# A change to a kernel

A Trainium2 kernel in Tile. Each change is traced through the code before it is run; then its result is given, and at the end why.

## The inputs

From the reference program:

~~~python
D_MODEL = 2048
BATCH = 1
SEQ = 512
DEPTH = 2
GRID_W = 64
CTX_LEN = 256
N_EVEN = (DEPTH + 1) // 2
N_ODD = DEPTH // 2
EPS = 1e-6
ROPE_THETA = 10000.0
ROPE_DIM = 64
QBLOCK = 128
POOL_WINDOWS = (2, 4, 8, 16)
POOL_GROUPS = 4
POOL_W = D_MODEL // 4
POOL_GC = POOL_W // POOL_GROUPS
MLA_HEADS = 12
MLA_NOPE = 128
MLA_VDIM = 128
MLA_QK = MLA_NOPE + ROPE_DIM
MLA_W = MLA_HEADS * MLA_VDIM
Q_RANK = D_MODEL // 4
KV_RANK = D_MODEL // 4
M_HEADS = 4
M_DQK = 128
M_DV = 256
M_QK_W = M_HEADS * M_DQK
M_V_W = M_HEADS * M_DV
M_CHUNK = 64
A_HEADS = 16
A_KV_HEADS = 2
A_HD = 64
A_GROUP = A_HEADS // A_KV_HEADS
A_W = A_HEADS * A_HD
A_KV_W = A_KV_HEADS * A_HD
WINDOW = 128
EV_SIZES = (POOL_W, POOL_W, Q_RANK, KV_RANK, ROPE_DIM, MLA_W)
EV_IN = POOL_W + POOL_W + Q_RANK + KV_RANK + ROPE_DIM + MLA_W
OD_SIZES = (M_QK_W, M_QK_W, M_V_W, M_V_W, 4 * M_HEADS, M_V_W, A_W, A_KV_W, A_KV_W, A_W)
OD_IN = 2 * M_QK_W + 3 * M_V_W + 4 * M_HEADS + 2 * A_W + 2 * A_KV_W
def setup_inputs(seed: int = 0) -> dict:
    key = jax.random.key(seed)
    ks = jax.random.split(key, 24)
    nrm = lambda k, shape, s: jax.random.normal(k, shape, F32) * s
    gain = lambda k, shape: 1.0 + 0.02 * jax.random.normal(k, shape, F32)
    f_bias = jnp.linspace(3.0, 6.0, M_HEADS, dtype=F32)
    gate_off = jnp.concatenate([jnp.zeros((M_HEADS,), F32), f_bias, jnp.zeros((M_HEADS,), F32), f_bias])
    return {
        'x': nrm(ks[0], (BATCH, SEQ, D_MODEL), 1.0),
        'c': nrm(ks[1], (BATCH, D_MODEL), 1.0),
        'ctx': nrm(ks[2], (BATCH, CTX_LEN, D_MODEL), 1.0),
        'c_ctx': nrm(ks[3], (D_MODEL,), 1.0),
        'ada_w': nrm(ks[4], (DEPTH, D_MODEL, 3 * D_MODEL), 0.5 * D_MODEL ** -0.5),
        'ada_b': nrm(ks[5], (DEPTH, 3 * D_MODEL), 0.02),
        'norm_w': gain(ks[6], (DEPTH, D_MODEL)),
        'ev_w_in': nrm(ks[7], (N_EVEN, D_MODEL, EV_IN), D_MODEL ** -0.5),
        'ev_q_norm': gain(ks[8], (N_EVEN, Q_RANK)),
        'ev_kv_norm': gain(ks[9], (N_EVEN, KV_RANK)),
        'ev_w_uq': nrm(ks[10], (N_EVEN, Q_RANK, MLA_HEADS * MLA_QK), Q_RANK ** -0.5),
        'ev_w_ukv': nrm(ks[11], (N_EVEN, KV_RANK, MLA_HEADS * (MLA_NOPE + MLA_VDIM)), KV_RANK ** -0.5),
        'ev_w_pool': nrm(ks[12], (N_EVEN, POOL_GROUPS, POOL_GC, POOL_GC), POOL_GC ** -0.5),
        'ev_pool_scale': gain(ks[13], (N_EVEN, POOL_W)),
        'ev_w_out': nrm(ks[14], (N_EVEN, EV_OUT, D_MODEL), EV_OUT ** -0.5),
        'od_w_in': nrm(ks[15], (N_ODD, D_MODEL, OD_IN), D_MODEL ** -0.5),
        'od_gate_b': gate_off + nrm(ks[16], (N_ODD, 4 * M_HEADS), 0.1),
        'od_head_norm': gain(ks[17], (N_ODD, M_V_W)),
        'od_sink': nrm(ks[18], (N_ODD, A_HEADS), 0.5),
        'od_w_out': nrm(ks[19], (N_ODD, OD_OUT, D_MODEL), OD_OUT ** -0.5),
        'final_norm': gain(ks[20], (D_MODEL,)),
    }
def setup_inputs(seed=0):
    import zlib
    import numpy as np
    out = dict(_drawn_inputs(seed))
    spreads = {}
    factors = {'ada_b': 4.112,
     'norm_w': 8.0,
     'ev_q_norm': 8.0,
     'ev_kv_norm': 8.0,
     'ev_w_uq': 4.655,
     'ev_pool_scale': 8.0,
     'od_head_norm': 8.0,
     'od_sink': 8.0,
     'final_norm': 2.873}
    for name, (base, spread) in spreads.items():
        noise = np.random.default_rng([zlib.crc32(name.encode()), seed]).standard_normal(out[name].shape)
        drawn = base * np.exp(spread * noise) if base else spread * noise
        out[name] = jnp.asarray(drawn.astype(out[name].dtype))
    for name, factor in factors.items():
        out[name] = (out[name] * factor).astype(out[name].dtype)
    return out
~~~

## The kernel

This version passes the check below. Parts that the changes do not touch are left out, as marked.

~~~python
import math
from contextlib import ExitStack
import concourse.bass as bass
import concourse.tile as tile
from concourse import mybir
from concourse._compat import with_exitstack
F32 = mybir.dt.float32
F32R = mybir.dt.float32r
AF = mybir.ActivationFunctionType
ALU = mybir.AluOpType
AX = mybir.AxisListType
PSUM = bass.MemoryType.PSUM
DRAM = bass.MemoryType.DRAM
P = 128
NX = 512
NC = 256
NT = 768
D = 2048
KC = 16
# ... lines 20 to 26 left out
C_ID, C_ONE, C_SEL, C_FOLD, C_N = 0, 128, 256, 258, 290
# ... lines 28 to 30 left out
def tile_hybrid_dit(ctx: ExitStack, tc: tile.TileContext, ts: dict, out: bass.AP, dbg=None, upto=99):
    nc = tc.nc
    T, V, S, G, DM = nc.tensor, nc.vector, nc.scalar, nc.gpsimd, nc.sync
# ... lines 34 to 40 left out
        def tile(self, shape, dt, name, tag, bufs=None):
            if tag == "pm" and "pm" not in self.bufs:
                if not self.one:
                    self.turn ^= 1
                tag = f"pm{self.turn}"
            return self.pool.tile(shape, dt, name=name, tag=tag, bufs=self.bufs[tag])
# ... lines 47 to 51 left out
        def tile(self, shape, dt, name, tag):
            return self.pool.tile(shape, dt, name=name, tag=tag, bufs=self.bufs)
    dpool = ctx.enter_context(tc.tile_pool(name="dscr", bufs=1, space=DRAM))
    cqd = [dpool.tile([P, NT], F32, name=f"cqd{i}") for i in range(4)]
    agd = [dpool.tile([P, NT], F32, name=f"agd{i}") for i in range(12)]
    zd = [dpool.tile([P, NT], F32, name=f"zd{i}") for i in range(16)]
    x1d = [dpool.tile([P, NX], F32, name=f"x1d{i}") for i in range(16)]
    akd = [dpool.tile([P, NT], F32, name=f"akd{i}") for i in range(2)]
# ... lines 60 to 64 left out
    st = cst.tile([P, KC, 32], F32, name="st")
    cc = cst.tile([P, 32], F32, name="cc")
    DM.dma_start(cc, ts["cc"])
    V.memset(st, 0.0)
    S.activation(st[:, :, 0], cc[:, 0:16], AF.Silu)
    S.activation(st[:, :, 1], cc[:, 16:32], AF.Silu)
    vec = cst.tile([P, V_N], F32, name="vec")
    DM.dma_start(vec, ts["vec"])
    con = cst.tile([P, C_N], F32, name="con")
    DM.dma_start(con, ts["con"])
# ... lines 75 to 77 left out
    fold = con[:, C_FOLD : C_FOLD + 32]
    av = [None] * 24
    wp = opool(ctx, "wp")
    tiny = opool(ctx, "tiny")
# ... lines 82 to 84 left out
    def load_w(src, n=1024, w=256, low=V):
        raw = wp.tile([P, 1024], F32, name="wraw", tag="wraw", bufs=3)
        DM.dma_start(raw[:, :n], src)
# ... lines 88 to 90 left out
            wh = wp.tile([P, 512], F32R, name="wh", tag="wh", bufs=4)
# ... lines 92 to 95 left out
    def ada_place(u, pb, n):
        a = cst.tile([P, 4, 2], F32, name=f"av{u}")
        for b4 in range(4):
            sl = slice(32 * b4, 32 * b4 + 32)
            ab = vec[sl, V_AB + 8 * u : V_AB + 8 * u + 8].rearrange("p (b v) -> p b v", v=2)
            V.tensor_tensor(a[sl, :, :n], pb[:, :n, b4::4].rearrange("p v b -> p b v"), ab[:, :, :n], op=ALU.add)
        av[u] = a
    def ada_steps(u, pp, tp, nb=3, nt=2):
        pa = pp.tile([P, 512], F32, name=f"pa{u}", tag="pm")
        for q in range(4):
            at = []
            for i in range(2):
                at.append(tp.tile([P, 2, 512], F32, name=f"at{u}_{q}_{i}", tag="ada", bufs=nb))
                DM.dma_start(at[i], ts["ada"][u, 2 * q + i].rearrange("p (k w) -> p k w", w=512))
            for qd in range(4):
                T.matmul(pa[32 * qd : 32 * qd + 32, :], st[:, 4 * q + qd, :], at[qd // 2][:, qd % 2, :],
                         start=q == 0, stop=q == 3, skip_group_check=True)
            if q == 3:
                tr = tp.tile([P, 16, 32], F32, name=f"ga{u}", tag="ga", bufs=1)
                V.transpose(tr.rearrange("p b r -> p (b r)"), pa)
                yield
                pb = pp.tile([32, 2, 16], F32, name=f"pb{u}", tag="pm")
# ... lines 118 to 123 stand in the diff
        for kc in range(16):
            at = tp.tile([P, 512], F32, name=f"at{u}_{kc}", tag="ada", bufs=nb)
# ... lines 126 to 138 stand in the diff
            tr = tp.tile([P, 512], F32, name="atr", tag=ttag, bufs=tbufs)
            V.transpose(tr, acc[v])
            V.tensor_reduce(red[:, v, :], tr.rearrange("p (b r) -> p b r", r=32), axis=AX.X, op=ALU.add)
            yield
        def finish():
            n = len(acc)
            pb = pp.tile([32, 2, 16], F32, name=f"pb{u}", tag="pm")
            T.matmul(pb[:, :n, :], fold, red[:, :n, :], start=True, stop=True)
            ada_place(u, pb, n)
        return finish
    class Background:
        def __init__(self, units, *args):
            self.it = self.steps(units, args)
        def steps(self, units, args):
            done = None
            for u in units:
                it = ada_vec_steps(u, *args)
                n = 0
                while True:
                    try:
                        next(it)
                    except StopIteration as e:
                        done = e.value
                        break
                    n += 1
                    if n == 16 and done:
                        done()
                    yield
            done()
        def step(self, n=1):
            for _ in range(n):
                next(self.it, None)
        def finish(self):
            for _ in self.it:
                pass
    def rstd_col(ps6, nb, mul=None, bufs=2):
        v1 = tiny.tile([P, 6], F32, name="rs1", tag="rs1", bufs=2)
        V.tensor_scalar(v1[:, :nb], ps6, EPS, None, op0=ALU.add)
        v2 = tiny.tile([P, 6], F32, name="rs2", tag="rs2", bufs=2)
        S.activation(v2[:, :nb], v1[:, :nb], AF.Sqrt)
        v3 = tiny.tile([P, 6], F32, name="rs3", tag="rs3", bufs=2)
        V.reciprocal(v3[:, :nb], v2[:, :nb])
        if mul is not None:
            v4 = tiny.tile([P, 6], F32, name="rs4", tag="rs4", bufs=2)
            V.tensor_scalar(v4[:, :nb], v3[:, :nb], mul, None, op0=ALU.mult)
            v3 = v4
        return v3
    def rows(v3, nb, pp, rb):
        for b0 in range(0, nb, 4):
            n = min(4, nb - b0)
            pb = pp.tile([P, 512], F32, name="prs", tag="pm")
            for b in range(n):
                dg = tiny.tile([P, P], F32, name="dg", tag="dg", bufs=2)
                V.tensor_scalar(dg, ident, v3[:, b0 + b : b0 + b + 1], None, op0=ALU.mult)
                T.matmul(pb[:, b * P : (b + 1) * P], ones, dg, start=b == 0, stop=b == n - 1, skip_group_check=True)
            V.tensor_copy(rb[:, b0 * P : (b0 + n) * P], pb[:, : n * P])
        return rb
    def stat_mm(ps6, sq, nb, d, first=True, last=True):
        col = onesd[d]
        for b in range(nb):
            T.matmul(ps6[:, b : b + 1], sq[:, b * P : (b + 1) * P], col,
                     start=first and b == 0, stop=last and b == nb - 1, skip_group_check=True)
# ... lines 201 to 206 left out
    def h_chunk(j, xt, rb, u0, layer, hh, hl, tp, vs=(0, 1), low=V):
# ... lines 208 to 213 left out
        t = tp.tile([P, PARTS[vs[-1]].stop - n0], F32, name="ht", tag="ht")
# ... lines 215 to 224 left out
    def tmode(px, pc, w, kcs, Hx, Hc, first, last):
        nb = len(px) if px is not None else len(pc)
        for i, kc in enumerate(kcs):
# ... lines 228 to 237 left out
        for i, kc in enumerate(kcs):
# ... lines 239 to 255 left out
        G.tensor_tensor(t2, sw, rope[1], op=ALU.mult)
        V.tensor_tensor(r[:, :NX], t1, t2, op=ALU.add)
    def rtmp(pool, bufs=1):
# ... lines 259 to 262 left out
    def h0_half(name):
        hp = opool(es0, name, side="right")
        for j in range(len(H0), len(H0) + 8):
            H0.append((hp.tile([P, NT], F32R, name=f"h0h{j}"), hp.tile([P, NT], F32R, name=f"h0l{j}")))
    h0_half("hp0")
    pp = ppool(esP, "ppA", px=4, pc=2, pm0=1, pm1=1)
    def new_px(n=1):
        return [pp.tile([P, 512], F32, name="px", tag="px", bufs=4) for _ in range(n)]
    def new_pc():
        return pp.tile([P, 2, 256], F32, name="pc", tag="pc", bufs=2)
# ... lines 273 to 305 left out
    for _ in range(FIRST):
        next(first_unit)
    rb0 = rows(r6, 6, pp, ssq0)
    for _ in first_unit:
# ... lines 310 to 312 left out
    pp.one = True
# ... lines 314 to 322 left out
    with tc.manual_schedule(engines={mybir.EngineType.PE}):
        ht = Ring(sp, 2)
# ... lines 325 to 354 left out
    KH = cp.tile([P, NT], F32R, name="KH")
    KL = cp.tile([P, NT], F32R, name="KL")
    ckv = [(cp.tile([P, NT], F32R, name=f"ckvh{j}"), cp.tile([P, NT], F32R, name=f"ckvl{j}")) for j in range(4)]
    esA = ExitStack()
    ap_ = opool(esA, "phA")
    OX, OC, NP = 8, 8 + NX + 8, 8 + NX + 8 + NC + 8
    def ta(name, n=NT):
        return ap_.tile([P, NP], F32, name=name, tag="ta", bufs=6)[:, :n]
    def c_evac(pairs, ssq):
        res = []
        for px, pc in pairs:
# ... lines 366 to 376 left out
    def c_norm(raw, v3, dst, vcol, tmp, pq, low=V):
# ... lines 378 to 384 left out
    pc = new_pc()
# ... lines 386 to 393 left out
    pp.one = False
    S.copy(kr[:, NX:], pc[:, 0, :])
    split(kr, KH, KL)
    bg = Background(range(8, 14), pp, ap_, 4, "ta", 6)
    def in_group(g, between=(), steps=(1, 1)):
        px, pc = new_px(2), new_pc()
        for kq in range(4):
            w = load_w(win[g, kq])
            bg.step(steps[0])
            tmode(px, [pc[:, b, :] for b in range(2)], w, range(4 * kq, 4 * kq + 4), HX0, HC0, kq == 0, kq == 3)
            bg.step(steps[1])
            if kq < len(between):
                between[kq]()
        return px, pc
    ssq = [ap_.tile([P, NT], F32, name="ssqc", tag="ssqc", bufs=1), 0]
    for g in range(2):
        px, pc = in_group(2 + g, steps=(2, 2))
        for b, r in enumerate(c_evac([(px[b], pc[:, b, :]) for b in range(2)], ssq)):
            G.dma_start(cqd[2 * g + b], r)
    p6 = pp.tile([P, 6], F32, name="cps6", tag="pm")
# ... lines 414 to 417 left out
    def pool_mean(g, px, pc):
        u = ta("pu", NP)
        G.memset(u, 0.0)
        S.copy(u[:, OX : OX + NX], px)
        S.copy(u[:, OC : OC + NC], pc)
        tab = ta("ptab", NP)
        G.dma_start(tab, ts["ptab"][g])
# ... lines 425 to 427 left out
        while n < wdw:
            nxt = ta("psm", NP)
            V.tensor_tensor(nxt[:, : NP - 2 * n + 1], s_[:, : NP - 2 * n + 1], s_[:, n : NP - n + 1], op=ALU.add)
# ... lines 431 to 433 left out
        dd = ta("pdd", NP)
        V.tensor_tensor(dd[:, OX : OX + m], s_[:, OX - hw : OX - hw + m], tab[:, OX : OX + m], op=ALU.mult)
        V.tensor_tensor(dd[:, OX : OX + m], dd[:, OX : OX + m], u[:, OX : OX + m], op=ALU.subtract)
        dh = ap_.tile([P, NP], F32R, name="pdh", tag="pdh", bufs=1)
        dl = ap_.tile([P, NP], F32R, name="pdl", tag="pdl", bufs=1)
        split(dd[:, OX : OX + m], dh[:, OX : OX + m], dl[:, OX : OX + m])
        return dh, dl
    def pool_mix(g, d):
        wpr = ta("wpr", P)
        G.dma_start(wpr, ts["w_pool"][:, g * P : (g + 1) * P])
        wpool = ap_.tile([P, P], F32R, name="wpoolh", tag="wpoolh")
        wpooll = ap_.tile([P, P], F32R, name="wpooll", tag="wpooll")
        split(wpr, wpool, wpooll)
        z = ta("pz")
        for sl, zs_ in ((slice(OX, OX + NX), slice(0, NX)), (slice(OC, OC + NC), slice(NX, NT))):
            qx = pp.tile([P, 512], F32, name="ppx", tag="pm")
            nn = zs_.stop - zs_.start
            for n, (w_, r_) in enumerate(((wpool, d[0]), (wpool, d[1]), (wpooll, d[0]))):
# ... lines 452 to 454 left out
    for pr in range(2):
        px, pc = in_group(4 + 2 * pr, steps=(1, 0))
        ds, zs = [], []
        def mean(b):
            ds.append(pool_mean(2 * pr + b, px[b], pc[:, b, :]))
        def mix(b):
            zs.append(pool_mix(2 * pr + b, ds[b]))
        mean(0)
        qx, qc = in_group(5 + 2 * pr, (lambda: mean(1), lambda: mix(0), lambda: None, lambda: mix(1)), (0, 0))
        for b in range(2):
            t = ta("psg")
            S.activation(t[:, :NX], qx[b], AF.Silu)
            S.activation(t[:, NX:], qc[:, b, :], AF.Silu)
# ... lines 468 to 474 stand in the diff
            S.activation(t[:, NX:], pc[:, b, :], AF.Silu)
            G.dma_start(agd[2 * i + b], t)
    bg.finish()
    esA.close()
    es0.close()
    esP.close()
    esP = ExitStack()
    pp = ppool(esP, "ppM", s2=2, pj=2, pm=2)
    def new_s2():
        return pp.tile([P, 1024], F32, name="s2", tag="s2")
    def new_pj():
        return pp.tile([P, 512], F32, name="pj", tag="pj")
    def new_pm(name="pm"):
        return pp.tile([P, 512], F32, name=name, tag="pm", bufs=2)
# ... lines 489 to 492 left out
    cq = [(cqp.tile([P, NT], F32R, name=f"cqh{j}"), cqp.tile([P, NT], F32R, name=f"cql{j}")) for j in range(4)]
    def tf(name, n=NT):
        return mp.tile([P, NT], F32, name=name, tag="tf", bufs=11)[:, :n]
    raw = []
    for j in range(4):
        raw.append(tf("cqr"))
        DM.dma_start(raw[j], cqd[j])
    c_norm(raw, rq, cq, V_QN, tf, pp, G)
    heads = [dict() for _ in range(12)]
    def tproj(w, src, evac):
        for sl in PARTS:
            t = new_pj()[:, : sl.stop - sl.start]
            for kc in range(4):
                W, L = w[kc]
                h, l = src[kc]
                for n, (w_, r_) in enumerate(((W, h), (W, l), (L, h))):
                    T.matmul(t, w_, r_[:, sl], start=kc == 0 and n == 0, stop=kc == 3 and n == 2)
                    yield sl.stop - sl.start
            with tc.high_priority():
                evac(t, sl)
    def p_nope(head, key):
        w = load_w(ts["ukk" if key == "k" else "uqn"][head], 512, P)
        h = mp.tile([P, NT], F32R, name=f"{key}nh", tag=f"{key}nh", bufs=3)
        l = mp.tile([P, NT], F32R, name=f"{key}nl", tag=f"{key}nl", bufs=3)
        heads[head][key] = (h, l)
        yield from tproj(w, ckv if key == "k" else cq, lambda t, sl: split(t, h[:, sl], l[:, sl]))
    def p_v(p):
        w = load_w(ts["ukv"][p])
        for b0 in (0, 2, 4):
            t = new_pj()
            for kc in range(4):
                for b in range(2):
                    ch, cl = (ckv[kc][i][:, (b0 + b) * P : (b0 + b + 1) * P] for i in range(2))
                    for n, (h_, w_) in enumerate(((ch, w[kc][0]), (ch, w[kc][1]), (cl, w[kc][0]))):
                        T.matmul(t[:, b * 256 : (b + 1) * 256], h_, w_,
                                 start=kc == 0 and n == 0 and b == 0, stop=kc == 3 and n == 2, skip_group_check=True)
                        yield 256
            if b0 == 0:
# ... lines 531 to 533 left out
            for a in range(2):
                vh, vl = heads[2 * p + a]["v"]
                with tc.high_priority():
                    split(tv[:, :, a * P : (a + 1) * P], vh[:, b0 : b0 + 2, :], vl[:, b0 : b0 + 2, :])
    def p_rope(p):
        w = load_w(ts["uqr"][p], 512, P)
# ... lines 540 to 544 left out
                S.copy(rr[:, sl], t)
        yield from tproj(w, cq, evac)
        for a in range(2):
            own, oth = slice(64 * a, 64 * a + 64), slice(64 - 64 * a, 128 - 64 * a)
            q = mp.tile([P, NT], F32R, name="qs", tag="qs", bufs=4)
            S.copy(q[own, :], rr[own, :])
            V.tensor_tensor(q[oth, :], rr[own, :], q[own, :], op=ALU.subtract)
            heads[2 * p + a]["qs"] = q
    def s_stage(un, qi):
        head, u = un
        H = heads[head]
# ... lines 556 to 565 stand in the diff
                T.matmul(s[:, c0 - k0 : c1 - k0], l_, r_[:, c0:c1], start=n == 0, stop=n == 4)
        s = s[:, :nk]
        nm = tiny.tile([P, 1], F32, name="nm", tag="nm", bufs=4)
        pr = tf("pr")
        sm = tiny.tile([P, 1], F32, name="sm", tag="sm", bufs=4)
        rs = tiny.tile([P, 1], F32, name="rs", tag="rs", bufs=4)
        with tc.high_priority():
            V.tensor_reduce(nm, s, axis=AX.X, op=ALU.max, negate=True)
            S.activation(pr[:, :nk], s, AF.Exp, bias=nm, scale=1.0, accum_out=sm)
            V.reciprocal(rs, sm)
            V.tensor_scalar(pr[:, :nk], pr[:, :nk], rs, None, op0=ALU.mult)
        H[(u, qi)] = pr
    def t_stage(un, qi):
        head, u = un
        H = heads[head]
# ... lines 581 to 585 left out
        for b0 in range(0, nk, 4):
            n = min(4, nk - b0)
            tp = new_pm("tp")
            for b in range(n):
                T.transpose(tp[:, b * P : (b + 1) * P], pr[:, (b0 + b) * P : (b0 + b + 1) * P], ident)
            tv = tp[:, : n * P].rearrange("p (b q) -> p b q", q=P)
            with tc.high_priority():
                split(tv, pth[:, b0 : b0 + n, qi * P : (qi + 1) * P], ptl[:, b0 : b0 + n, qi * P : (qi + 1) * P])
    def o_stage(un):
        head, u = un
        H = heads[head]
# ... lines 597 to 599 left out
        if u == 0:
            H["g"] = tf("gt")
            DM.dma_start(H["g"], agd[head])
            H["z"] = tf("zt")
        o = new_pm("om")
        for b in range(nk):
            for n, (v_, p_) in enumerate(((vh, pth), (vh, ptl), (vl, pth))):
                T.matmul(o[:, :256], v_[:, 6 - nk + b, :], p_[:, b, :],
                         start=b == 0 and n == 0, stop=b == nk - 1 and n == 2)
        sl = slice(u * 256, (u + 1) * 256)
        V.tensor_tensor(H["z"][:, sl], o[:, :256], H["g"][:, sl], op=ALU.mult)
        if u == 2:
            G.dma_start(zd[4 + head], H["z"])
    def projections():
        yield from p_v(0)
        yield from p_nope(0, "k")
        yield from p_nope(1, "k")
        yield from p_rope(0)
        yield from p_nope(0, "q")
        yield from p_nope(1, "q")
        for p in range(1, 6):
            yield from p_nope(2 * p, "k")
            yield from p_nope(2 * p, "q")
            yield from p_rope(p)
            yield from p_v(p)
            yield from p_nope(2 * p + 1, "k")
            yield from p_nope(2 * p + 1, "q")
# ... lines 627 to 629 left out
        raw = wp.tile([P, 1024], F32, name="wraw", tag="wraw", bufs=3)
# ... lines 631 to 633 left out
    def zx_pool(name, js):
        zxp = opool(ezx, name, side="right")
        for j in js:
            ZX.append((zxp.tile([P, NX], F32R, name=f"zxh{j}"), zxp.tile([P, NX], F32R, name=f"zxl{j}")))
# ... lines 638 to 655 left out
        p0.extend(new_pj() for _ in range(2))
# ... lines 657 to 675 left out
    with tc.manual_schedule(engines={mybir.EngineType.PE}):
# ... lines 677 to 681 left out
        for i, un in enumerate(units):
# ... lines 683 to 694 left out
    if upto <= 0:
        for j in range(16):
            t = wp.tile([P, NT], F32, name="dbgt", tag="wraw", bufs=3)
            DM.dma_start(t, zd[j])
            DM.dma_start(dbg["z"][j], t)
# ... lines 700 to 702 left out
    x1 = [x1p.tile([P, NT], F32, name=f"x1_{j}") for j in range(KC)]
    ssq1 = [x1p.tile([P, n], F32, name=f"ssq1_{v}") for v, n in enumerate((NX, NC))]
# ... lines 705 to 707 left out
    tz = opool(etz, "tz")
    ZC = [(zcp.tile([P, NC], F32R, name=f"zch{j}"), zcp.tile([P, NC], F32R, name=f"zcl{j}")) for j in range(KC)]
    begun = set()
    def out0_evac(g, vs, px, pc):
        for b in range(2):
            j = 2 * g + b
            xr = tz.tile([P, NT], F32, name="xr", tag="ht", bufs=3)
            sq = tz.tile([P, NT], F32, name="sq1", tag="ht", bufs=3)
            sl = slice(PARTS[vs[0]].start, PARTS[vs[-1]].stop)
            DM.dma_start(xr[:, sl], ts["xT"][j][:, sl])
            ga = av[8 + j // 4]
            for v in vs:
                p_ = px[b] if v == 0 else pc[:, b, :]
                V.scalar_tensor_tensor(x1[j][:, PARTS[v]], p_, ga[:, j % 4, v : v + 1], xr[:, PARTS[v]], op0=ALU.mult, op1=ALU.add)
            if 0 in vs:
                G.dma_start(x1d[j], x1[j][:, :NX])
            S.activation(sq[:, sl], x1[j][:, sl], AF.Square)
            for v in vs:
                if v not in begun:
                    G.tensor_copy(ssq1[v], sq[:, PARTS[v]])
                    begun.add(v)
                else:
                    (G if j < KC - 1 else V).tensor_tensor(ssq1[v], ssq1[v], sq[:, PARTS[v]], op=ALU.add)
    def zc_load(q):
        raw = wp.tile([P, 1024], F32, name="wraw", tag="wraw", bufs=3)
        for i in range(4):
            j = 4 * q + i
            zr = raw[:, NC * i : NC * i + NC]
            DM.dma_start(zr, zd[j][:, NX:])
            split(zr, *ZC[j], low=G if i == 3 else V)
    for n, _ in enumerate(first):
        if n == 30:
            zc_load(0)
    out0_evac(0, (0,), p0, None)
# ... lines 742 to 748 stand in the diff
        for kq in range(4):
# ... lines 750 to 756 stand in the diff
    def stats1(v):
        nb = (4, 2)[v]
        p6 = pp.tile([P, 6], F32, name="ps6b", tag="pm")
        stat_mm(p6[:, :nb], ssq1[v], nb, D)
        rows(rstd_col(p6[:, :nb], nb), nb, pp, ssq1[v])
    JOINT = range(1, 6)
    for g in JOINT:
# ... lines 764 to 774 stand in the diff
            h_chunk(j, x1[j], ssq1, 12, 1, *((HX[j][i], None) for i in range(2)), Ring(tz, 3), (0,), G if j % 2 else V)
            if j % 4:
                yield
    hxs = hx_chunks()
    for g in (0, 6, 7):
        out0(g, (1,), hxs)
    for _ in hxs:
        pass
    etz.close()
    ezc.close()
    odw = ts["od_in"]
    G_MQ, G_AQ, G_AZ = 6, 8, 12
    def x_group_t(g):
        px = new_px(2)
# ... lines 789 to 798 left out
    for i in range(2):
        for b, px in enumerate(x_group_t(G_MQ + i)):
            q = htp.tile([P, NX], F32, name="mqt", tag="mqt", bufs=2)
            S.mul(q, px, M_SCALE)
            G.dma_start(qxd[2 * i + b], q)
# ... lines 804 to 808 left out
    DM.dma_start(con2, ts["con2"])
# ... lines 810 to 818 left out
    pcs = [new_pc() for _ in range(2)]
# ... lines 820 to 822 left out
    for kq in range(8):
        w = load_w(ts["od_mv0"][kq], 544, 272)
# ... lines 825 to 828 left out
    for b in range(6):
        src = allp[b] if b < 4 else allc[b - 4]
        V.tensor_tensor(GT[:, b, :], src[:, 256:272], gb, op=ALU.add)
    def vx_store(h, parts):
# ... lines 833 to 836 left out
        G.dma_start(vxd[h], t)
# ... lines 838 to 847 left out
    for i in range(2):
        px, pc = new_px(2), new_pc()
# ... lines 850 to 873 left out
    S.activation(g2, g1, AF.Exp, scale=-1.0)
    V.tensor_scalar(g3, g2, 1.0, None, op0=ALU.add)
    S.activation(g4, g3, AF.Ln)
    V.tensor_scalar(g1, g3, 1.0, None, op0=ALU.subtract)
    V.tensor_tensor(g1, g2, g1, op=ALU.subtract)
    V.reciprocal(g2, g3)
    V.tensor_tensor(g1, g1, g2, op=ALU.mult)
    V.tensor_tensor(g4, g4, g1, op=ALU.add)
    V.tensor_scalar(g3, fc, 0.0, None, op0=ALU.min)
# ... lines 883 to 887 left out
        return pp.tile(shape, F32, name=name, tag="pm", bufs=2)
# ... lines 889 to 908 left out
        V.tensor_reduce(mx, ar, axis=AX.X, op=ALU.max)
        V.tensor_tensor(m0r[d], pt_, mx, op=ALU.max)
# ... lines 911 to 913 left out
        S.activation(wr, ar, AF.Exp, bias=nm0, scale=1.0)
# ... lines 915 to 930 left out
    pm0 = pmt("pm0", [P, 2, 4])
    for d in range(2):
        dg4 = gs.tile([4, 4], F32, name="dg4", tag="dg4", bufs=2)
        V.tensor_scalar(dg4, ident[0:4, 0:4], m0r[d], None, op0=ALU.mult)
        T.matmul(pm0[:, d, :], ones[0:4, :], dg4, start=d == 0, stop=d == 1, skip_group_check=True)
# ... lines 936 to 938 left out
    for d in range(2):
# ... lines 940 to 957 left out
        for b in range(4):
            T.matmul(ptr[:, b : b + 1], LF[:, b, d, :], ones[:, 0:1], start=b == 0, stop=b == 3, skip_group_check=True)
        tr = gs.tile([4, 4], F32, name="tr", tag="tr", bufs=2)
        V.tensor_copy(tr, ptr)
        M = gs.tile([4, 4, P], F32, name="Mr", tag="Mr", bufs=1)
        carry = m0r[d]
        for b in order:
# ... lines 965 to 967 left out
            V.tensor_tensor(nxt, M[:, b, last : last + 1], tr[:, b : b + 1], op=ALU.add)
            carry = nxt
        G.memset(negM[d].bitcast(F32), 0.0)
        V.tensor_scalar(negM[d][0:4], M, -1.0, None, op0=ALU.mult)
        nM = gs.tile([4, 4, P], F32, name="nM", tag="cmx", bufs=2)
        V.tensor_scalar(nM, M, -1.0, None, op0=ALU.mult)
# ... lines 974 to 979 left out
    V.tensor_tensor(mcol, mcol, beta, op=ALU.add)
    S.activation(enm, mcol, AF.Exp, scale=-1.0)
    mB = gp.tile([P, 4, 2, 4], F32, name="mB")
    BI = gp.tile([P, 16, 2, 4], F32, name="BI")
    for d in range(2):
        order = (0, 1, 2, 3) if d == 0 else (3, 2, 1, 0)
        V.tensor_copy(mB[:, order[0], d, :], m0b[:, d, :])
        for i in range(3):
            V.tensor_tensor(mB[:, order[i + 1], d, :], mB[:, order[i], d, :], tot[:, order[i], d, :], op=ALU.add)
        for i in range(4):
            s_ = order[i]
            V.tensor_copy(BI[:, 4 * s_ + s_, d, :], rho[:, s_, d, :])
            for k in range(i, 3):
                V.tensor_tensor(BI[:, 4 * s_ + order[k + 1], d, :], BI[:, 4 * s_ + order[k], d, :], tot[:, order[k], d, :], op=ALU.add)
    eg.close()
    ea = ExitStack()
    bg = Background(range(20, 24), pp, opool(ea, "ada1"), 4, "atr", 1)
    def mv_group(h):
        px, pc = new_px(2), new_pc()
# ... lines 999 to 1007 stand in the diff
    def ctx_state(h, vc):
        for d in range(2):
            wv = cm.tile([P, 2, 258], F32, name="wv", tag="wv", bufs=1)
            for b in range(2):
                V.tensor_scalar(wv[:, b, :], vc[:, b, :], wcol[:, b, d, h : h + 1], None, op0=ALU.mult)
            wh = cm.tile([P, 2, 258], F32R, name="wvh", tag="wvh", bufs=1)
            wl = cm.tile([P, 2, 258], F32R, name="wvl", tag="wvl", bufs=1)
            split(wv, wh, wl)
            pc0 = pmt("pc0", [P, 258])
            for b in range(2):
                kh, kl = (m_[:, b, h * P : (h + 1) * P] for m_ in mkc)
                for n, (k_, w_) in enumerate(((kh, wh), (kh, wl), (kl, wh))):
                    T.matmul(pc0, k_, w_[:, b, :], start=b == 0 and n == 0, stop=b == 1 and n == 2)
            split(pc0, C0[4 * d + h][0], C0[4 * d + h][1])
    ctx_state(0, vc)
    for h in range(1, 4):
        ctx_state(h, mv_group(h))
# ... lines 1025 to 1031 stand in the diff
    for b in range(2):
        t = cm.tile([P, NX], F32, name="akx", tag="kxt", bufs=2)
        S.copy(t, px[b])
        G.dma_start(akd[b][:, :NX], t)
    t = cm.tile([P, 2, NC], F32, name="akc", tag="vxt", bufs=1)
    S.copy(t, pc)
    for b in range(2):
        G.dma_start(akd[b][:, NX:], t[:, b, :])
    if upto <= 2:
        for i in range(8):
            t = cm.tile([P, 258], F32, name="dbg2", tag="wv", bufs=1)
            V.tensor_tensor(t, C0[i][0], C0[i][1], op=ALU.add)
            DM.dma_start(dbg["c0"][i], t)
        DM.dma_start(dbg["LF"], LF)
        DM.dma_start(dbg["II"], II)
        DM.dma_start(dbg["enm"], enm)
        DM.dma_start(dbg["mB"], mB)
        for d in range(2):
            DM.dma_start(dbg["negM"][d], negM[d])
# ... lines 1051 to 1056 left out
    pp = ppool(esP, "ppL", px=4, pm=4)
    def pm4(name, shape):
        return pp.tile(shape, F32, name=name, tag="pm", bufs=4)
# ... lines 1060 to 1064 left out
    DM.dma_start(selr[0:36], ts["selh"])
    selh = lp.tile([36, 4, P], F32R, name="selh")
    S.copy(selh.rearrange("p h t -> p (h t)"), selr[0:36])
    def m_q(h):
        q = lp.tile([P, NX], F32, name="mq", tag="mq", bufs=1)
        DM.dma_start(q, qxd[h])
        qh = lp.tile([P, NX], F32R, name="mqh", tag="mqh", bufs=1)
        ql = lp.tile([P, NX], F32R, name="mql", tag="mql", bufs=1)
        split(q, qh, ql)
        return q, qh, ql
    def m_oz(h):
        oz = lp.tile([P, 4, 256], F32, name="oz", tag="oz", bufs=2)
        px = new_px(4)
        for kq in range(8):
            w = load_w(ts["od_oz"][h, kq], 1024, 512)
# ... lines 1080 to 1082 left out
        for b in range(4):
# ... lines 1084 to 1087 left out
            V.tensor_tensor(oz[:, b, :], oz[:, b, :], sz[:, c : c + 256], op=ALU.mult)
        return oz
    def m_kv(h):
        kr_ = lt("mkr")
        DM.dma_start(kr_, kxd[h])
        kh = lp.tile([P, NX], F32R, name="mkh", tag="mkh", bufs=1)
        kl = lp.tile([P, NX], F32R, name="mkl", tag="mkl", bufs=1)
        split(kr_, kh, kl)
# ... lines 1096 to 1105 left out
    def m_head(h, q, kv, oz):
        q32, qh, ql = q
        kh, kl, vh, vl = kv
# ... lines 1109 to 1127 left out
        for s_ in range(4):
            sc = pm4("sc", [P, 512])
            ks = slice(s_ * P, (s_ + 1) * P)
# ... lines 1131 to 1146 left out
        hs = lp.tile([P, 4, 256], F32, name="hs", tag="hs", bufs=1)
# ... lines 1148 to 1194 left out
    for b, px in enumerate(x_group_t(G_AQ)):
        S.copy(aq0[b], px)
    for b, px in enumerate(x_group_t(G_AZ)):
# ... lines 1198 to 1202 left out
    pp = ppool(esP, "ppW", px=2, s2=2, pm=1, po=1)
    def new_px2(n=2):
        return [pp.tile([P, 512], F32, name="px", tag="px", bufs=2) for _ in range(n)]
    def new_w2():
        return pp.tile([P, 1024], F32, name="s2", tag="s2", bufs=2)
# ... lines 1208 to 1210 left out
    def wt(name, n):
        return ap2.tile([P, NT], F32, name=name, tag="wt", bufs=8)[:, :n]
    def wq_split(src):
# ... lines 1214 to 1216 left out
        for a in range(2):
            own, oth = slice(64 * a, 64 * a + 64), slice(64 - 64 * a, 128 - 64 * a)
# ... lines 1219 to 1221 left out
            res.append(q)
        return res
    qs, zg = {}, {}
    def steps(px, w, kcs, bs, Hs, first, last):
        for b in bs:
            for i, kc in enumerate(kcs):
                W, L = (t[:, b * P : (b + 1) * P] for t in w[i])
                for n, (w_, r_) in enumerate(((W, 0), (W, 1), (L, 0))):
                    T.matmul(px[b], w_, Hs[kc][r_], start=first and i == 0 and n == 0, stop=last and i == len(kcs) - 1 and n == 2)
                    yield
    def w_proj(i):
        for g in (G_AQ + i, G_AZ + i):
            px = new_px2()
            if g < G_AZ:
                qs[i] = []
            else:
                zg[i] = ap2.tile([P, 2, NX], F32, name="wzg", tag="wzg", bufs=2)
            for kq in range(4):
                w = load_w(odw[g, kq])
                kcs = range(4 * kq, 4 * kq + 4)
                for b in range(2):
                    yield from steps(px, w, kcs, (b,), HX, kq == 0, kq == 3)
                    if kq == 3 and g < G_AZ:
                        qs[i] += wq_split(px[b])
                    elif kq == 3:
                        S.activation(zg[i][:, b, :], px[b], AF.Silu)
    def w_bounds(nb):
        b0, b1 = max(0, nb - 1), min(4, nb + 2)
        return b0, b1, (b1 - b0) * P
    class Softmax:
        def __init__(self, i, nb):
            self.i, self.nb, self.prs = i, nb, []
            self.nmx = tiny.tile([P, 4], F32, name="wmx", tag="wmx", bufs=2)
            self.ssm = tiny.tile([P, 4], F32, name="wsm", tag="wsm", bufs=2)
        def heads(self, pair):
            i, nb = self.i, self.nb
            g = i // 2
            b0, b1, nl = w_bounds(nb)
            nk = nl + NC
            mk = (msk[:, P:], msk, msk, msk3)[nb]
# ... lines 1262 to 1273 stand in the diff
                V.tensor_tensor_reduce(pr[:, :nk], s[:, 512 - nl : 768], mk[:, :nk], 1.0, -3e38, ALU.add, ALU.max, mx)
                V.scalar_tensor_tensor(self.nmx[:, a : a + 1], mx, -A_SCALE, nsink[:, 4 * i + a : 4 * i + a + 1], op0=ALU.mult, op1=ALU.min)
                S.activation(pr[:, :nk], pr[:, :nk], AF.Exp, bias=self.nmx[:, a : a + 1], scale=A_SCALE, accum_out=self.ssm[:, a : a + 1])
                self.prs.append(pr)
        def end(self):
            i = self.i
            nk = w_bounds(self.nb)[2] + NC
            es = tiny.tile([P, 4], F32, name="wes", tag="wes", bufs=2)
            V.tensor_tensor(es, self.nmx, vec[:, V_SINK + 4 * i : V_SINK + 4 * i + 4], op=ALU.add)
            S.activation(es, es, AF.Exp)
            V.tensor_tensor(es, es, self.ssm, op=ALU.add)
            r3 = tiny.tile([P, 4], F32, name="wr3", tag="wr3", bufs=2)
            V.reciprocal(r3, es)
            for a in range(4):
                if a % 2:
                    S.mul(self.prs[a][:, :nk], self.prs[a][:, :nk], r3[:, a : a + 1])
                else:
                    V.tensor_scalar(self.prs[a][:, :nk], self.prs[a][:, :nk], r3[:, a : a + 1], None, op0=ALU.mult)
    def out_steps(g, px):
        for kq in range(4):
# ... lines 1294 to 1297 left out
            w = load_w(ts["od_out"][g, kq])
            yield from steps(px, w, range(4 * kq, 4 * kq + n), range(2), Z, kq == 0, False)
        ends.append((px, w[2:]))
    def z_load(j):
        raw = wp.tile([P, 1024], F32, name="wraw", tag="wraw", bufs=3)
        for i in range(2):
            DM.dma_start(raw[:, 512 * i : 512 * i + 512], z1d[j + i])
            h, l = Z[j + i]
            V.tensor_copy(h, raw[:, 512 * i : 512 * i + 512])
            G.tensor_tensor(l, raw[:, 512 * i : 512 * i + 512], h, op=ALU.subtract)
    def fillers():
        nonlocal Z, ezf
        for i in range(1, 4):
            yield from w_proj(i)
# ... lines 1312 to 1315 left out
        pxs.append(new_px2())
        yield from out_steps(0, pxs[0])
        for g in (1, 2):
            t = new_w2()
            pxs.append([t[:, :512], t[:, 512:]])
            yield from out_steps(g, pxs[g])
# ... lines 1322 to 1325 left out
    def run(n):
        for _ in range(n):
            next(fill, None)
    with tc.manual_schedule(engines={mybir.EngineType.PE}):
        run(PRE)
    KHw = [ap2.tile([P, NT], F32R, name=f"KHw{g}") for g in range(2)]
    KLw = [ap2.tile([P, NT], F32R, name=f"KLw{g}") for g in range(2)]
    akr, avr = (wt(f"ak{b}", NT) for b in range(2))
    DM.dma_start(akr, akd[0])
    DM.dma_start(avr, akd[1])
    kro = wt("kro", NT)
# ... lines 1337 to 1346 left out
    for b0 in (0, 4):
# ... lines 1348 to 1361 left out
    qs[0] = [q for r in aq0 for q in wq_split(r)]
    zg[0] = az0
    def w_values(i, nb, kc, prs, st_):
        g = i // 2
        b0, b1, nl = w_bounds(nb)
        nb_ = b1 - b0
        qq = slice(nb * P, (nb + 1) * P)
# ... lines 1369 to 1425 left out
        for _ in fill:
            pass
        for px, w in ends:
# ... lines 1429 to 1436 left out
    def out_evac(g, px, sl=slice(0, NX)):
        for b in range(2):
# ... lines 1439 to 1441 left out
            ga = av[20 + j // 4]
# ... lines 1443 to 1450 left out
    def finish(sl):
        n = sl.stop - sl.start
        p6 = pp.tile([P, 6], F32, name="ps6c", tag="pm")
        stat_mm(p6[:, :2], ssq2[:, sl], 2, D)
        rb = rows(rstd_col(p6[:, :2], 2), 2, pp, fp.tile([P, n], F32, name="rb2", tag="rb2", bufs=2))
        for j in range(0, KC, 2):
            o = fp.tile([P, 2, n], F32, name="ot", tag="ot", bufs=8)
            for i in range(2):
                (G if j in (4, 8, 12) and i else V).tensor_tensor(o[:, i, :], x2[j + i][:, sl], rb, op=ALU.mult)
            DM.dma_start(out[j : j + 2, :, sl].rearrange("j p t -> p j t"), o)
# ... lines 1461 to 1464 left out
    pp = ppool(esP, "ppF", px=4, pm=2)
    for g in range(3, 7):
        px = new_px(2)
# ... lines 1468 to 1473 left out
        px = [p_[:, :256] for p_ in new_px(2)]
# ... lines 1475 to 1491 left out
def pack(inputs):
# ... lines 1493 to 1498 left out
    ada = []
# ... lines 1500 to 1541 left out
        for hf in range(2):
# ... lines 1543 to 1580 left out
def kernel(**inputs):
# ... lines 1582 to 1587 left out
    arrays, ts = {}, {}
    for name, a in pack(inputs).items():
        arrays[f"in_{name}_dram"] = a
        ts[name] = nc.dram_tensor(f"in_{name}_dram", a.shape, _mybir.dt.from_np(a.dtype), kind="ExternalInput").ap()
# ... lines 1592 to 1597 left out
~~~

## The check

Each version is built for the chip and then run in the instruction-level simulator with its race detector on. The run must end, and the outputs must be finite and agree with the reference within bounds. A version can fail by a data race, a semaphore race, a deadlock, NaN or inf, wrong values, a read of memory that it has not written, or a refusal by the build. The simulator fills memory that was never written with NaN and refuses most reads of bytes that still belong to an earlier tile. Tile gives a tile its slot at its first write; tiles of one tag take their slots in the order in which the code first writes them, while other ready work may be reordered; a deadlock over slots is found when the kernel is built.

## Change 1, to the kernel above

~~~diff
--- before.py
+++ after.py
@@ -118,6 +118,24 @@
                 T.matmul(pb, fold, tr[:, :, 0:2].rearrange("p b v -> p v b"), start=True, stop=True)
                 ada_place(u, pb, 2)
             yield
+    def ada_pe_steps(u, pp, tp, nb):
+        pa = pp.tile([P, 512], F32, name=f"pa{u}", tag="pm")
+        for q in range(4):
+            at = []
+            for i in range(4):
+                kc = 4 * q + i
+                at.append(tp.tile([P, 512], F32, name=f"at{u}_{kc}", tag="ada", bufs=nb))
+                DM.dma_start(at[i], ts["ada"][u, kc // 2][:, (kc % 2) * 512 : (kc % 2) * 512 + 512])
+            for qd in range(4):
+                T.matmul(pa[32 * qd : 32 * qd + 32, :], st[:, 4 * q + qd, :], at[qd], start=q == 0, stop=q == 3, skip_group_check=True)
+            if q == 3:
+                tr = ta("gat", 512).rearrange("p (b r) -> p b r", r=32)
+                V.transpose(tr.rearrange("p b r -> p (b r)"), pa)
+                yield
+                pb = pp.tile([32, 2, 16], F32, name=f"pb{u}", tag="pm")
+                T.matmul(pb, fold, tr[:, :, 0:2].rearrange("p b v -> p v b"), start=True, stop=True)
+                ada_place(u, pb, 2)
+            yield
     def ada_vec_steps(u, pp, tp, nb, ttag, tbufs):
         both = u < 20
         acc = [tp.tile([P, 512], F32, name=f"acc{u}_{v}", tag=f"acc{v}", bufs=1) for v in range(2 if both else 1)]
@@ -126,13 +144,11 @@
             DM.dma_start(at, ts["ada"][u, kc // 2][:, (kc % 2) * 512 : (kc % 2) * 512 + 512])
             if kc == 0:
                 V.tensor_scalar(acc[0], at, st[:, kc, 0:1], None, op0=ALU.mult)
+                if both:
+                    S.mul(acc[1], at, st[:, kc, 1:2])
             else:
-                V.scalar_tensor_tensor(acc[0], at, st[:, kc, 0:1], acc[0], op0=ALU.mult, op1=ALU.add)
-            if both:
-                m = acc[1] if kc == 0 else at
-                S.mul(m, at, st[:, kc, 1:2])
-                if kc:
-                    G.tensor_tensor(acc[1], acc[1], m, op=ALU.add)
+                for v, a in enumerate(acc):
+                    V.scalar_tensor_tensor(a, at, st[:, kc, v : v + 1], a, op0=ALU.mult, op1=ALU.add)
             yield
         red = tiny.tile([P, 2, 16], F32, name="red", tag="red", bufs=2)
         for v in range(len(acc)):
@@ -468,7 +484,11 @@
             V.tensor_tensor(t, zs[b], t, op=ALU.mult)
             G.dma_start(zd[2 * pr + b], t)
     for i in range(6):
-        px, pc = in_group(8 + i, steps=(2, 1) if i < 4 else (2, 2))
+        if i < 2:
+            pe = ada_pe_steps(18 + i, pp, ap_, 4)
+            px, pc = in_group(8 + i, (lambda: next(pe), lambda: next(pe), lambda: next(pe), lambda: (next(pe), next(pe))), (0, 0))
+        else:
+            px, pc = in_group(8 + i, steps=(2, 2))
         for b in range(2):
             t = ta("sag")
             S.activation(t[:, :NX], px[b], AF.Silu)
@@ -556,10 +576,9 @@
         (kh, kl), (qh, ql), qs = H["k"], H["q"], H["qs"]
         k0 = 0 if u < 2 else NX
         nk = NT - k0
-        hs = slice(64 * (head % 2), 64 * (head % 2) + 64)
         s = new_s2()
         qq = slice(u * 256 + qi * P, u * 256 + qi * P + P)
-        prs = ((qh[:, qq], kh), (qh[:, qq], kl), (ql[:, qq], kh), (qs[:, qq], KH), (qs[hs, qq], KL[hs]))
+        prs = ((qh[:, qq], kh), (qh[:, qq], kl), (ql[:, qq], kh), (qs[:, qq], KH), (qs[:, qq], KL))
         for n, (l_, r_) in enumerate(prs):
             for c0 in range(k0, NT, 512):
                 c1 = min(c0 + 512, NT)
@@ -742,7 +761,7 @@
     esP.close()
     esP = ExitStack()
     pp = ppool(esP, "ppO", px=4, pc=2, pm=2)
-    bg = Background(range(14, 20), pp, tz, 4, "ht", 3)
+    bg = Background(range(14, 18), pp, tz, 4, "ht", 3)
     def out0(g, vs, between=None):
         px = new_px(2) if 0 in vs else None
         pc = new_pc() if 1 in vs else None
@@ -750,7 +769,7 @@
             w = load_w(ts["ev_out"][g, kq])
             if g == 1 and kq < 3:
                 zc_load(kq + 1)
-            bg.step(4)
+            bg.step(3)
             tmode(px, pc and [pc[:, b, :] for b in range(2)], w, range(4 * kq, 4 * kq + 4), ZX, ZC, kq == 0, kq == 3)
             next(between, None) if between else None
         out0_evac(g, vs, px, pc)
@@ -764,11 +783,11 @@
         out0(g, (0, 1))
     for g in (6, 7):
         out0(g, (0,))
-    bg.finish()
     ezx.close()
     ehx, ehc, eht = (ExitStack() for _ in range(3))
     hxp = opool(ehx, "hx", side="right")
     HX = [(hxp.tile([P, NX], F32R, name=f"hxh{j}"), hxp.tile([P, NX], F32R, name=f"hxl{j}")) for j in range(KC)]
+    bg.finish()
     stats1(0)
     def hx_chunks():
         for j in range(KC):
@@ -999,9 +1018,10 @@
         pv = [px[b // 2][:, 256 * (b % 2) : 256 * (b % 2) + 256] for b in range(4)]
         for kq in range(4):
             w = load_w(odw[1 + h, kq])
-            bg.step(5)
             kcs = range(4 * kq, 4 * kq + 4)
+            bg.step(2)
             kmode(pv, w, kcs, HX, kq == 0, kq == 3, 2)
+            bg.step(3)
             kmode([pc[:, b, :] for b in range(2)], w, kcs, HC, kq == 0, kq == 3, 2)
         vx_store(h, [p_.rearrange("p (a b) -> p a b", b=256) for p_ in px])
         return vc_store([pc])
@@ -1025,7 +1045,7 @@
     px, pc = new_px(2), new_pc()
     for kq in range(4):
         w = load_w(odw[5, kq])
-        bg.step(4)
+        bg.step(2)
         tmode(px, [pc[:, b, :] for b in range(2)], w, range(4 * kq, 4 * kq + 4), HX, HC, kq == 0, kq == 3)
     bg.finish()
     ea.close()
@@ -1262,12 +1282,10 @@
             qq = slice(nb * P, (nb + 1) * P)
             ss_ = [new_w2() for _ in pair]
             for a, s in zip(pair, ss_):
-                T.matmul(s[:, 512 - nl : 512], qs[i][a][:, qq], KHw[g][:, b0 * P : b1 * P], start=True, stop=False)
-                T.matmul(s[:, 512:768], qs[i][a][:, qq], KHw[g][:, NX:], start=True, stop=False)
-            for dst, ks in ((slice(512 - nl, 512), slice(b0 * P, b1 * P)), (slice(512, 768), slice(NX, NT))):
-                for a, s in zip(pair, ss_):
-                    hf = slice(64 * (a % 2), 64 * (a % 2) + 64)
-                    T.matmul(s[:, dst], qs[i][a][hf, qq], KLw[g][hf, ks], start=False, stop=True)
+                q = qs[i][a][:, qq]
+                for n, K in enumerate((KHw[g], KLw[g])):
+                    T.matmul(s[:, 512 - nl : 512], q, K[:, b0 * P : b1 * P], start=n == 0, stop=n == 1)
+                    T.matmul(s[:, 512:768], q, K[:, NX:], start=n == 0, stop=n == 1)
             for a, s in zip(pair, ss_):
                 pr = wt("wpr_", 640)
                 mx = tiny.tile([P, 1], F32, name="wm1", tag="wm1", bufs=4)
~~~

### Trace

1. The diff, in order.
- A new generator `ada_pe_steps` uses a "pm" bank `pa`, "ada" tiles, a "ta" tile, a "pm" tile `pb`, and `ada_place`.
- In `ada_vec_steps` the second accumulator moves from ScalarE plus GpSimd to VectorE.
- The gate groups i = 0, 1 run units 18 and 19 through `between` with steps (0, 0), and the others step (2, 2).
- `s_stage` contracts `qs` with all of `KL`.
- The phase O background covers units 14 to 17 at 3 steps, and `bg.finish()` moves below the HX allocation.
- `mv_group` splits 5 steps into 2 and 3, and the `od_w_in` group 5 steps 2.
- `Softmax.heads` uses full `KLw` and another matmul order.

2. `ada_pe_steps` indices. For q = 0, i = 0..3, kc is 0..3, and the source is `ts["ada"][u, kc // 2][:, (kc % 2) * 512 ...]`. For q = 2, kc is 8..11, rows 4 and 5. For q = 3, kc is 12..15, rows 6 and 7. This is the addressing of `ada_vec_steps`, and `ada_steps` reads `2 * q + i` with two 512-wide halves, which gives the same blocks. The stationary `st[:, 4 * q + qd, :]` is [128, 32] and pairs with `at[qd]`, kc = 4q + qd. The indices agree.

3. PSUM state of `pa`. Each quadrant 32qd receives four matmuls, q = 0..3, with `start=q == 0`. Could the start of qd = 1 clear the bits of qd = 0? The Trainium skill's PSUM page gives the zero region as one bank times the 32-partition quadrants written, so each start clears only its own quadrant. The outputs are [32, 512] fp32, one bank, at starts 0, 32, 64 and 96. All four use K = 128, so they are column tiles, not different row tiles.

4. The fold. `V.transpose` gives tr[32qd + i, b, r] = pa[32qd + r, 32b + i]. Only r = 0, 1 carry the two vectors, since `V.memset(st, 0.0)` precedes the two Silu writes. `tr[:, :, 0:2]` rearranged to p v b is [128, 2, 16], and `pb` is [32, 2, 16]. `ada_place` reads `pb[:, :n, b4::4]`, 4 columns per b4. The bytes read lie inside the 512 written columns of the "gat" tile, though its slot is NP = 792 wide; no unwritten byte is touched.

5. Is `ta` bound? It is defined later in the same function than `ada_pe_steps`, but the body runs only in the gate loop, after `def ta`. `.rearrange("p (b r) -> p b r", r=32)` of 512 gives 16 by 32, and merging it back is contiguous.

6. Number of `next` calls. The yields are: after q = 0, 1, 2; inside q = 3 after the transpose; and at the end of q = 3. That is five. The lambdas give one at kq 0, 1, 2 and two at kq 3, five in all, so no StopIteration reaches the build and `ada_place` runs. The lambda reads `pe` inside the same trip, so late binding gives the right generator.

7. Slots in phase A. "ada" has bufs 4 and one q holds four tiles live at once. Could a background tile hold a fifth? Steps before the loop: 2 groups * 4 * 4 = 32, plus 2 * 4 = 8, so 40. Units take 16 + 2 = 18 yields, so unit 10 has done kc 0..3. Each of its tiles is read in its own step, by VectorE and once by ScalarE, so it is released without anything later in the code. For q = 1 the loads wait for the four matmuls of q = 0, which wait only on loads issued earlier. No cycle.

8. "pm" in phase A has pm0 and pm1, one slot each, with `pp.one = False`. `pa` takes one turn and `pb` the other. No background step runs between (steps 0, 0), so no third tile asks for `pa`'s slot while it accumulates. Unit 19's `pa` returns to unit 18's slot and waits for the transpose, which needs only its matmuls. `pb` may wait for an earlier `ppx` or `pb` evacuation, already coded. "gat" is one more "ta" tile, released by the fold matmul, before "sag" is written.

9. Background completion. Loops i = 2..5 give 4 * 4 * 4 = 64, total 104, against 6 * 18 = 108; `bg.finish()` before `esA.close()` takes the remaining four and the last `done()`. Units 8 to 13 are placed.

10. `ada_vec_steps`. At kc = 0 `S.mul` writes `acc[1]`. At kc = 1..15, `V.scalar_tensor_tensor(a, at, st[:, kc, v : v + 1], a, ...)` reads `a` and overwrites it elementwise. All operands start at partition 0, so the quadrant hang of the skill's vector page does not arise, and Tile orders the same-engine accumulation through the tile. For u ≥ 20, `acc` has one entry and `if both` is skipped. Scalar first, then add: same sum.

11. `s_stage`. `qs` has q rounded in `own` and, by `ALU.subtract`, its remainder in `oth`. Old `KL[hs]` read half 0 for even heads and half 1 for odd heads, so both halves hold the low part of the key; `split(kr, KH, KL)` writes the whole. The full product adds remainder times low part, a term about the square of the rounding error. Does it corrupt? No, it completes the product. `hs` is not needed in the lines left.

12. `Softmax.heads`. Old `KLw[g][hf, ks]` likewise read both halves for each g (a % 2). The writes of `KLw` are left out, but those reads needed both. Now bank 0 columns 512 - nl..512 (nl at most 384) start at n = 0 and accumulate at n = 1; columns 512..768 lie in the second bank. Order: bank 0 start, bank 1 start, bank 0 add, bank 1 add. Neither start clears the other's bank. `hf` has no later use in the printed lines.

13. Phase O. Units 14..17 need 4 * 18 = 72 steps. JOINT gives 5 * 4 * 3 = 60 and groups 6, 7 give 24, so 84, and the last `done()` runs on step 73. The moved `finish` finds an empty iterator; `tz` and `ppO` are open there anyway. `h_chunk(..., 12, 1, ...)` needs av[12..19]: 12, 13 from phase A, 14..17 here, 18, 19 from the gate loop. None is None, and `cst` holds each under its own name.

14. `mv_group`: unit steps are 16 + 1 = 17, 68 in all. Three groups at 20 give 60, and group 5 and `bg.finish()` complete them. The three steps now between the two `kmode` calls may place a `pb` matmul there, in a "pm" bank apart from px and pc, so open sums are not cleared.

15. Weighing. Every gathered suspicion closed: counts, slots, zero regions, halves of KL, and av coverage. The riskiest new access is the write of `pa` by four column tiles held across a whole group, closed by `start=q == 0` per quadrant and by steps (0, 0), which keep other "pm" tiles out. What remains is unseen text around `kmode` and `KLw`. The forecast is that the version will pass.

Verdict before the run: it passes the check (chance of passing: 93 in 100).

### Result

The version passed the check. It also gave the right result on a Trainium2 chip.

## Why change 1 passed

A near version deadlocked:

~~~text
DeadlockException: Deadlock detected!
Tile dg_5242 (needed by I-5243, InstTensorScalarPtr from kernel.py::208) is waiting for a slot of tag 'dg' (without tag= or offset=, a tile's tag is its name) of pool 'tiny' (bufs=2); all of that tag's slots are held by dg_5236, dg_5239.
Tile ga18_3606 (needed by I-3607, InstStreamTranspose from kernel.py::133) is waiting for a slot of tag 'acc0' of pool 'phA' (bufs=1); all of that tag's slots are held by acc10_0_2763.
Tile at19_4_3755 (needed by I-3756, InstDMACopy from kernel.py::128) is waiting for a slot of tag 'ada' of pool 'phA' (bufs=4); all of that tag's slots are held by at19_0_3685, at19_1_3687, at19_2_3689, at19_3_3691.
[cut]
~~~

From that version to this one:

~~~diff
--- before.py
+++ after.py
@@ -130,5 +130,5 @@
                 T.matmul(pa[32 * qd : 32 * qd + 32, :], st[:, 4 * q + qd, :], at[qd], start=q == 0, stop=q == 3, skip_group_check=True)
             if q == 3:
-                tr = tp.tile([P, 16, 32], F32, name=f"ga{u}", tag="acc0", bufs=1)
+                tr = ta("gat", 512).rearrange("p (b r) -> p b r", r=32)
                 V.transpose(tr.rearrange("p b r -> p (b r)"), pa)
                 yield
~~~

The place most likely to break is the transpose in `ada_pe_steps`. It runs in gate groups 0 and 1, where `(0, 0)` suspends the background. By then 40 of its steps have run, so unit 10 has added only kc 0 to 3 and its `acc0` accumulator is still live.

The line that holds is `tr = ta("gat", 512).rearrange("p (b r) -> p b r", r=32)`. It takes one of six "ta" slots. The printed "ta" users before it finish without a later background step: for example, a "psg" tile goes to `zd` by DMA, and each "atr" tile is transposed and reduced before its `yield`.

The near version put `tr` in tag `acc0` with bufs=1. The message names the holder: `ga18_3606` waits for `acc10_0_2763`. That accumulator ends only in unit 10's later steps, whose "ada" loads come after unit 19's. `at19_4_3755` waits while `at19_0` to `at19_3` hold all four slots. Their matmuls likely wait for `pa19`'s "pm" slot, still held by `pa18` until the blocked transpose reads it. That link is not in the printed part of the message; the `dg_5242` wait is likely downstream.

The deciding rule, that slots of a tag are taken in code order, is stated with the check.

The trace in hindsight. The forecast was right. Two clauses were false. Step 7 says that the matmuls of q = 0 "wait only on loads issued earlier", but they also wait for the "pm" slot of `pa`. Step 8 says that the transpose "needs only its matmuls", but it also needs a slot for the tile it writes, which is the wait that the message reports. No step examined the deciding risk in full. Step 7 placed unit 10 at kc 0 to 3 but used that only for the "ada" tiles. Step 8 closed the transpose tile with "released by the fold matmul", which covers its release and not who holds the six "ta" slots before its first write. Step 15 ranked the `pa` write highest, while the near version broke at the tile that receives the transpose. The counts 40, 104 of 108, and 84 against 72 recount correctly. Steps 12 and 13 leaned on left-out lines: the `KLw` writes and the body of `h_chunk`. The pass and the right chip result settle these for this version.

To carry over. When inserted work runs while a generator is suspended, check for each tile it writes whether a live tile of the suspended work holds that tag's slot, and whether that holder's release depends on work coded later.
